# A change to a kernel

A Trainium2 kernel in raw Bass. Each change is traced through the code before it is run; then its result is given, and at the end why.

## The inputs

From the reference program:

~~~python
D_MODEL = 1024
BATCH = 1
SEQ = 1024
DEPTH = 2
CHUNK = 64
CONV_W = 4
EPS = 1e-6
F32 = jnp.float32
GDN_HEADS = 4
GDN_DK = 128
GDN_DV = 128
GDN_W = GDN_HEADS * GDN_DV
SSD_HEADS = 16
SSD_P = 64
SSD_N = 128
SSD_GROUPS = 2
SSD_W = SSD_HEADS * SSD_P
RET_HEADS = 4
RET_DK = 128
RET_DV = 128
RET_W = RET_HEADS * RET_DV
ROPE_BASE = 10000.0
MIX_W = GDN_W + SSD_W + RET_W
GDN_SIZES = [GDN_HEADS * GDN_DK, GDN_HEADS * GDN_DK, GDN_W, GDN_W, GDN_HEADS, GDN_HEADS]
SSD_SIZES = [SSD_W, SSD_GROUPS * SSD_N, SSD_GROUPS * SSD_N, SSD_W, SSD_HEADS]
RET_SIZES = [RET_HEADS * RET_DK, RET_HEADS * RET_DK, RET_W, RET_W]
IN_SIZES = GDN_SIZES + SSD_SIZES + RET_SIZES
N_IN = sum(IN_SIZES)
GDN_CONV_CH = 2 * GDN_HEADS * GDN_DK + GDN_W
SSD_CONV_CH = SSD_W + 2 * SSD_GROUPS * SSD_N
kernel_name = "hybrid_gdn_ssd_retention_parallel_groups"
_drawn_inputs = setup_inputs
def setup_inputs(seed: int = 0) -> dict:
    key = jax.random.key(seed)
    ks = jax.random.split(key, 16)
    nrm = jax.random.normal
    def inv_softplus_dt(k, shape):
        dt = jnp.exp(jax.random.uniform(k, shape, F32, np.log(1e-3), np.log(1e-1)))
        return dt + jnp.log(-jnp.expm1(-dt))
    return {
        "x": nrm(ks[0], (BATCH, SEQ, D_MODEL), F32),
        "pre_norm": 1.0 + 0.05 * nrm(ks[1], (DEPTH, D_MODEL), F32),
        "post_norm": 1.0 + 0.05 * nrm(ks[2], (DEPTH, D_MODEL), F32),
        "w_in": nrm(ks[3], (DEPTH, D_MODEL, N_IN), F32) * D_MODEL ** -0.5,
        "gdn_conv": nrm(ks[4], (DEPTH, CONV_W, GDN_CONV_CH), F32) * CONV_W ** -0.5,
        "gdn_A_log": jnp.log(jax.random.uniform(ks[5], (DEPTH, GDN_HEADS), F32, 1.0, 16.0)),
        "gdn_dt_bias": inv_softplus_dt(ks[6], (DEPTH, GDN_HEADS)),
        "gdn_norm": 1.0 + 0.05 * nrm(ks[7], (DEPTH, GDN_DV), F32),
        "ssd_conv": nrm(ks[8], (DEPTH, CONV_W, SSD_CONV_CH), F32) * CONV_W ** -0.5,
        "ssd_conv_b": 0.02 * nrm(ks[9], (DEPTH, SSD_CONV_CH), F32),
        "ssd_A_log": jnp.log(jax.random.uniform(ks[10], (DEPTH, SSD_HEADS), F32, 1.0, 16.0)),
        "ssd_dt_bias": inv_softplus_dt(ks[11], (DEPTH, SSD_HEADS)),
        "ssd_D": 1.0 + 0.1 * nrm(ks[12], (DEPTH, SSD_HEADS), F32),
        "ssd_norm": 1.0 + 0.05 * nrm(ks[13], (DEPTH, SSD_W), F32),
        "ret_norm": 1.0 + 0.05 * nrm(ks[14], (DEPTH, RET_DV), F32),
        "w_out": nrm(ks[15], (DEPTH, MIX_W, D_MODEL), F32) * MIX_W ** -0.5,
    }
def setup_inputs(seed=0):
    import zlib
    import numpy as np
    out = dict(_drawn_inputs(seed))
    spreads = {}
    factors = {'gdn_norm': 2.947, 'ret_norm': 3.054, 'ssd_conv_b': 3.076}
    for name, (base, spread) in spreads.items():
        noise = np.random.default_rng([zlib.crc32(name.encode()), seed]).standard_normal(out[name].shape)
        drawn = base * np.exp(spread * noise) if base else spread * noise
        out[name] = __import__('jax').numpy.asarray(drawn.astype(out[name].dtype))
    for name, factor in factors.items():
        out[name] = (out[name] * factor).astype(out[name].dtype)
    return out
~~~

## The kernel

This version passes the check below. Parts that the changes do not touch are left out, as marked.

~~~python
from contextlib import ExitStack
import numpy as np
import concourse.bass as bass
from concourse import mybir
ALU = mybir.AluOpType
ACT = mybir.ActivationFunctionType
F32 = mybir.dt.float32
F32R = mybir.dt.float32r
P = 128
D, SEQ, DEPTH = 1024, 1024, 2
HALF = 512
NT = HALF // P
KD = D // P
PARTS = DEPTH * SEQ // HALF
EPS = 1e-6
GH, SH, RH = 4, 16, 4
SG, SP = 2, 64
HG = SH // SG
DK = 128
NDEC = GH + SH
NSM = GH + NDEC
LEVELS = 7
TAPS = 4
GROUPS = 4
PC = 256
N_GDN_PC, N_GZ, N_BC, N_SZ, N_SX, N_RET = 6, 2, 2, 2, 2, 8
PIECES = ([("gz", 0)] + [("gdn", i) for i in range(4)] + [("gz", 1)] + [("gdn", i) for i in range(4, N_GDN_PC)]
# ... lines 28 to 30 left out
AT = {piece: i for i, piece in enumerate(PIECES)}
W_RING = 2
Q = KD
SBUF = 224 * 1024 - 1
UNITS = D // PC
SLOTS = 2
MIX_BANKS = (2, 3, 4, 5, 6)
LAM = [1.0 - 2.0 ** (-5.0 - h) for h in range(RH)]
C_ID, C_UP, C_LOW, C_ONE, C_PW = 0, 128, 256, 384, 512
C_PW2 = C_PW + 8
C_ZERO = C_PW2 + 8
C_LEV = C_ZERO + 4
C_DM = C_LEV + LEVELS * 128
C_QD = C_DM + RH * 128
C_KD = C_QD + RH * 128
C_END = C_KD + RH
ROPE = NT * (DK // 2 + DK)
Q_CONV, Q_BIAS, Q_PRE, Q_MIX = 0, 96, 108, 116
Q_END = Q_MIX + 16
R_A, R_DT, R_D, R_END = 0, NDEC, 2 * NDEC, 2 * NDEC + SH
# ... lines 51 to 110 left out
    def add(step, *needs):
        out.append((step, needs))
# ... lines 113 to 154 left out
def make_plan():
    mix = [s for p in range(PARTS) for s in mixing_steps(p)]
    front = front_steps()
    plan, at, outs, tail = [], {}, [], []
    clock = {"pe": 0, "act": 0, "dve": 0, "pool": 0, "port": 0, "dma": 0, "table": None}
    def run(engine, work, *after, shared=False):
        begin = max([clock[engine], clock["port"] if shared else 0] + [at.get(e, 0) for e in after])
        clock[engine] = begin + work
        if shared:
            clock["port"] = begin + work - 100
        return clock[engine] + 60
    def act(work, *after, table=None):
        if table and table != clock["table"]:
            clock["table"] = table
            work += TABLE
        return run("act", work, *after)
    def dma(work, *after):
        return run("dma", work, *after) + 1700
    def load_piece(n, after=()):
        for half in range(2):
            at["w_in", n, half] = dma(MB if n // len(PIECES) % 2 else MB // 2, *after)
    def needs(step):
# ... lines 177 to 191 left out
            return [("small", p)]
        if k == "small2":
            return [("small_turn", p)]
        if k == "out":
            return [("mixT", p, r[0], 2 * r[2] + 1), ("unit", out_no(step))]
        if k == "split_out":
            return [("raw", out_no(step))]
        if k in ("gdn_decay", "gdn_turn"):
            return [("small2", p) if k == "gdn_decay" else ("silu", 24 * p + 3 * r[0] + 2)]
        if k == "gdn_x0":
            return [("xt", p, r[0])]
        if k == "gdn_p":
            return [("x", p, *r)]
        if k == "gdn_xx":
            return [("pp", p, *r), ("xt", p, *r)]
        if k == "gdn_s":
            return [("state", p, r[0], r[1] - 1), ("kq", p, r[0])] if r[1] else [("kq", p, r[0])]
        if k == "gdn_v":
            return [("resid", p, *r), ("xt", p, r[0], LEVELS), ("vb", p, r[0])]
        if k == "gdn_o":
# ... lines 212 to 253 left out
    def play(step):
        k, p = step[:2]
        r = step[2:]
        after = needs(step)
        pe = lambda w: run("pe", w, *after, "banks")
        dve = lambda w, *e: run("dve", w, *e)
        both = lambda w, *e: run("dve", w, *e, shared=True)
        pool = lambda w, *e: run("pool", w, *e, shared=True)
        def mark(name, time):
            at[name] = time
        def put(name, time, engine, work):
            at["_"] = time
            at[name] = run(engine, work, "_")
# ... lines 267 to 341 left out
            mark("n", act(1100, "n"))
            dve(900, "n")
            mark("n", dve(900, "n"))
            mark("rstd", pool(1640, "n"))
            mark(("kdc", p, r[0]), dve(640))
        elif k == "gdn_gram":
            mark("n", pe(8 * LINE))
            mark("a", dve(1100, "n", ("et", p, r[0])))
            mark("n", both(700, "a"))
            mark(("xt", p, r[0]), both(640, "n"))
            mark(("kq", p, r[0]), pool(1400))
            dve(640)
        elif k == "gdn_x0":
            mark("n", pe(4 * TURN))
            mark(("x", p, r[0], 1), act(560, "n"))
            mark(("xt", p, r[0], 1), 0)
            mark(("vb", p, r[0]), dve(900, "rstd"))
        elif k == "gdn_p":
            h, lv = r
            mark("n", pe(4 * LINE))
            mark(("pp", p, h, lv), dve(640, "n"))
            if lv > 1:
                after = []
                mark("n", pe(4 * TURN))
                mark(("xt", p, h, lv), act(560, "n"))
        elif k == "gdn_xx":
            h, lv = r
            mark("n", pe(4 * LINE))
            mark(("x", p, h, lv + 1) if lv < LEVELS - 1 else ("xt", p, h, LEVELS), dve(640, "n"))
        elif k == "gdn_s":
            mark("n", pe(LINE) + 100)
# ... lines 373 to 386 left out
        elif k in ("gdn_fin2", "ret_fin2"):
# ... lines 388 to 400 left out
            dve(640, "n")
        elif k == "x_turn":
            for c in range(NT):
                mark("n", pe(4 * TURN) + 100)
                mark(("xt_ssd", p, r[0], c), act(500, "n"))
        elif k == "ssd_l":
            mark("n", pe(8 * TURN))
            mark("x", both(600))
            pool(1050, "x")
            mark("n", dve(1250, "n"))
            mark(("ssd_diff", p, *r), both(700, "n"))
        elif k == "ssd_exp":
            mark(("ssd_exp", p, *r), act(1060, *after, table="exp"))
        elif k == "ssd_mask":
            mark(("ssd_lg", p, *r), both(1200, *after))
        elif k == "ssd_y":
            g, c = r
            mark("z", pe(4 * LINE))
            mark("y", pe(8 * LINE))
            mark("w", pe(4 * LINE))
# ... lines 421 to 472 left out
    def bank_due(step):
        tags = [tag for pool, tag in bank_uses(step) if pool == "mix"]
        times = []
        for j, tag in enumerate(tags):
            n = len(held) + j - len(MIX_BANKS)
            if 0 <= n < len(held):
                times.append(at.get(("emptied", held[n]), FAR) - 440 * j)
        return max(times, default=0)
# ... lines 481 to 495 left out
        for chain, s in side_steps(step):
# ... lines 497 to 526 left out
    def due(step):
        return max([at.get(e, 0) for e in needs(step)] + [bank_due(step)])
    mix_at = front_at = apart = 0
    while mix_at < len(mix) or front_at < len(front) or outs or turns or any(sides.values()):
# ... lines 531 to 540 left out
        step = mix[mix_at] if mix_at < len(mix) and known(mix[mix_at]) else None
# ... lines 542 to 545 left out
        front_needs = [n for n in front[front_at][1] if n not in done] if front_at < len(front) else [None]
        wait = due(step) - now if step else OUT_WAIT + 1
        late = not front_needs and due(front[front_at][0]) > now + LATE
        stuck = any(n and n[0] not in ("split", "rescale") for n in front_needs) or front_at == len(front)
        unit = outs[0] if outs and ("small", smalls) in done and (outs[0][1] % 2 or ("split_out", *outs[0][1:4]) in done) else None
        if unit and due(unit) <= now + NEAR and (late or stuck or wait > OUT_WAIT and apart >= APART):
            emit(outs.pop(0))
            apart = 0
# ... lines 554 to 557 left out
        elif front_needs and front_needs[0] and front_needs[0][0] in ("split", "rescale"):
            chain = sides["split" if front_needs[0][0] == "split" else "scale"]
            emit(chain.pop(0))
        else:
            later = [x for x in (step, side, unit, *turns[:1], *([] if front_needs else [front[front_at][0]])) if x and known(x)]
            later = [due(x) for x in later if due(x) < FAR]
            assert later, (mix[mix_at:mix_at + 1], front[front_at:front_at + 1], front_needs)
            clock["pe"] = max(now + 1, min(later))
    return plan
def emptied_by_act(step, tag):
    k = step[0]
    return (k in ("small", "small2", "gdn_x0", "x_turn") or k == "gdn_p" and tag != step
            or (k, tag[-1]) in (("gdn_turn", "q"), ("gdn_s", "q"), ("bc_turn", 0), ("ret_turn", "k")))
def half_after(p, i, half):
    return ("proj", p, i + half, 1 - half, Q - 1)
OUT_WAIT = 2500
LATE = 1000
SPLIT_FROM = 7
APART = 10
NEAR = 300
FAR = 1e12
SLICE, LINE, TURN, UNIT, TABLE, MB = 705, 224, 109, 24 * 119, 1283, 3200
TAIL = (PARTS * GROUPS - 1) * UNITS
def out_no(step):
    return (step[1] * GROUPS + step[2]) * UNITS + step[3]
def unit_split_no(u):
    return u - GROUPS * UNITS * ((u // (GROUPS * UNITS) + 1) // 2)
def split_no(n):
    return n - len(PIECES) * ((n // len(PIECES) + 1) // 2)
def loads_done(n):
    return sum(32 if m // len(PIECES) % 2 else 16 for m in range(n % W_RING, n + 1, W_RING))
def kept_done(n):
    return sum(32 for m in range(n % W_RING, n + 1, W_RING) if m // len(PIECES) % 2 == 0)
def slot_of(p, i, half):
    kind = PIECES[i][0]
    if kind == "gdn":
        return 10 * p + (2 * PIECES[i][1] + half) // 3
    if kind == "sx":
        return 10 * p + 4 + PIECES[i][1]
    if kind == "ret":
        return 10 * p + 6 + PIECES[i][1] // 2
    return None
def slot_reader(n):
    p, j = divmod(n, 10)
    if j < 4:
        return ("gdn_gram", p, j)
    if j < 6:
        return ("x_turn", p, j - 4)
    return ("ret_o", p, j - 6, NT - 1)
def gate_of(p, i):
    kind = PIECES[i][0]
    return {"gz": 4 * p, "sz": 4 * p + 1 + (PIECES[i][1] if kind == "sz" else 0), "ret": 4 * p + 3}.get(kind)
def frees(p, i, half):
    need = []
    n = slot_of(p, i, half)
    if n is not None and n >= SLOTS:
        need.append(slot_reader(n - SLOTS))
    g = gate_of(p, i)
    if g is not None and g >= 2:
        need.append(("mix_turn", (g - 2) // 4, (g - 2) % 4))
    if PIECES[i][0] == "bc" and p:
        need.append(("ssd_y", p - 1, SG - 1, NT - 1))
    return need
def no_state(step):
    return step[1] % 2 == 0 and step[3] == 0
def bank_uses(step):
    k = step[0]
    if k == "norm":
        return [("mix", (*step, j)) for j in range(2)]
    if k in ("small", "small_turn", "small2", "gdn_decay", "gdn_x0", "gdn_xx", "gdn_v"):
        return [("mix", step)]
    if k == "gdn_p":
        return [("mix", step)] + [("mix", (*step, "t"))] * (step[3] > 1)
    if k == "proj":
        return [("proj", step[:4])] if step[4] == 0 else []
    if k == "out":
        return [("mix", step)]
    if k == "gdn_turn":
        return [("mix", (*step, j)) for j in "kqv"]
    if k == "gdn_s":
        return [] if no_state(step) else [("mix", (*step, j)) for j in "kq"]
    if k == "gdn_gram":
# ... lines 640 to 659 left out
def hybrid_kernel(nc, x, w_in, w_small, w_out, cons, rope, pars, rows, post_norm, out):
# ... lines 661 to 669 left out
    x1 = nc.dram_tensor("x_mid", (SEQ, D), F32, kind="Internal").ap()
    wo_split = nc.dram_tensor("wo_split", (GROUPS * UNITS, 2, P, 4 * PC), F32, kind="Internal").ap()
    w_split = nc.dram_tensor("w_split", (len(PIECES), 2, P, KD * PC), F32, kind="Internal").ap()
    with ExitStack() as ctx:
        def sb(name, *shape, dtype=F32):
            return ctx.enter_context(nc.sbuf_tensor(name, [P, *shape], dtype))
        def sem(name):
            return ctx.enter_context(nc.semaphore(name))
        ps = ctx.enter_context(nc.psum_tensor("ps", [P, 8, 512], F32))
# ... lines 679 to 720 left out
        X, XT, PP, bT0, kr, kdc, vb, bT1, aT, att, qr = (wk[:, i] for i in range(11))
# ... lines 722 to 725 left out
        gT = flat[:, 512:1024].rearrange("p (c n) -> p c n", c=NT)
        xt = flat[:, 1024:3072].rearrange("p (c n) -> p c n", c=NT)
        xdt1, xw1 = flat[:, 3072:3584], flat[:, 3584:4096]
        LGs = (flat[:, 4096:5120], flat[:, 5120:6144])
# ... lines 730 to 737 left out
        small = flat[:, 3072:3072 + NT * NSM].rearrange("p (t n) -> p t n", t=NT)
# ... lines 739 to 747 left out
        tail_in = [sem(f"last_unit_loaded{i}") for i in range(UNITS)]
        x_in = [sem(f"x_loaded{i}") for i in range(4)]
        last_in = [sem(f"x_last_loaded{i}") for i in range(NT)]
        pars_in, later = sem("pars_loaded"), sem("later_consts_loaded")
        xf_in = sem("xf_loaded")
        x_stored = [sem(f"x_stored{t}") for t in range(NT)]
        rope_in, post_in = sem("rope_loaded"), sem("post_loaded")
        act_step, dve_step, pool_step = sem("act_step"), sem("dve_step"), sem("pool_step")
        names = ["nega_ready", "x_squares", "x_rstd", "x_normed", "sm_abs", "sm_exp", "sm_beta_exp", "sm_decays",
                 "conv_begun", "conv_done", "silu_done", "gdn_k_squares", "gdn_sums", "gdn_rstd", "gdn_diff", "gdn_exp", "gdn_et", "gdn_xt", "gdn_kq", "o_gated",
                 "gdn_used", "o_squares", "o_mean", "o_rstd", "o_mixed", "ssd_diff", "ssd_exp", "ssd_lg", "ssd_xdt", "ssd_xw", "ssd_xd",
                 "ssd_state", "ssd_ygated", "ssd_squares", "ssd_chunk_squares", "ssd_mean", "ssd_rstd", "ssd_mixed", "ret_rot", "ret_sum", "ret_kd",
                 "gdn_state", "ret_state", "f_squares", "f_rstd", "f_done",
                 "states_clear", "w_hi_ready", "w_lo_ready", "wsm_hi_ready", "wsm_lo_ready",
                 "wo_hi_ready", "wo_lo_ready", "mix_hi"]
        S = {n: sem(n) for n in names}
        ident = con[:, C_ID:C_ID + P]
        upper = con[:, C_UP:C_UP + P]
        lower = con[:, C_LOW:C_LOW + P]
# ... lines 767 to 769 left out
        def bank(tag):
            return ps[:, bank_of[tag], :]
        def bank4(tag, n=NT):
            return bank(tag).rearrange("p (c n) -> p c n", c=n)
        def wait_filled(eng, tag):
            eng.wait_ge(filled[bank_of[tag]], use_of[tag] + 1)
        def wait_emptied(eng, tag):
            eng.wait_ge(emptied[bank_of[tag]], use_of[tag] + 1)
        def empty(ins, tag):
            ins.then_inc(emptied[bank_of[tag]], 1)
        def over_rows(a, n=NT):
            return a.unsqueeze(1).broadcast_to([P, n, a.shape[1]])
        def over_cols(a, m=P):
            return a.unsqueeze(2).broadcast_to([P, a.shape[1], m])
# ... lines 784 to 838 left out
        def ssd_before(s):
            m = NT * (SG * s[1] + s[2]) + s[3] - 1
            return ("ssd_y", m // (NT * SG), m // NT % SG, m % NT)
        def slot_wait(eng, n):
            if n is None or n < SLOTS:
                return
            r = slot_reader(n - SLOTS)
            if r[0] == "gdn_gram":
                wait_filled(eng, (*r, 1))
                eng.wait_ge(S["gdn_kq"], GH * r[1] + r[2] + 1)
            elif r[0] == "x_turn":
                wait_filled(eng, (*r, NT - 1))
            else:
                wait_filled(eng, r)
        def gate_wait(eng, G):
            if G >= 2:
                wait_filled(eng, ("mix_turn", (G - 2) // 4, (G - 2) % 4, NT - 1))
        def x_rows(p, t):
            r = (p % 2) * HALF + t * P
            return (x if p < 2 else x1)[r:r + P, :]
        def tail_parts(u):
            at = (slice(None), u // 2, slice(u % 2 * 4 * PC, (u % 2 + 1) * 4 * PC))
            return w_hi[at], w_lo[at]
        def kept_units(n):
            return sum(units[m][0] == "out" and units[m][1] % 2 == 0 for m in range(n % 2, n + 1, 2))
# ... lines 864 to 949 left out
        def loaded_unit(eng, u):
            n = unit_no[u]
            eng.wait_ge(wo_in[n % 2], 16 * (n // 2 + 1))
        def wsm_parts(p):
            r, n = unit_no["small", p] % 2, KD * NSM
            return wo[:, r, 0:n], wo_parts[:, r, 0:n], wo_parts[:, r, n:2 * n]
        @block.tensor
        def _(pe):
            last_use = {}
            def opened(tag):
                if use_of[tag]:
                    pe.wait_ge(emptied[bank_of[tag]], use_of[tag])
                return bank(tag)
            def close(ins, tag):
                ins.then_inc(filled[bank_of[tag]], 1)
            def mm(o, a, b, start=True, stop=True):
                return nc.tensor.matmul(o, a, b, start=start, stop=stop)
            def turn(o, a):
                return nc.tensor.transpose(o, a, ident)
            pe.wait_ge(loaded, 16)
            for s in plan:
# ... lines 971 to 989 left out
                elif k == "small_turn":
                    wait_emptied(pe, ("small", p))
                    b = opened(s)
                    for t in range(NT):
# ... lines 994 to 1058 left out
                elif k == "gdn_decay":
                    h = s[2]
                    wait_emptied(pe, ("small2", p))
                    b = opened(s)
                    for c in range(NT):
                        i = turn(b[:, c * P:(c + 1) * P], cum[:, c, h:h + 1].broadcast_to([P, P]))
                    close(i, s)
                elif k == "gdn_turn":
                    h = s[2]
                    n = 10 * p + h
                    pe.wait_ge(S["silu_done"], 24 * p + 3 * h + 3)
                    for name in "kqv":
                        j = "qkv".index(name)
# ... lines 1072 to 1076 left out
                elif k == "gdn_gram":
                    h = s[2]
                    own = slot[:, (10 * p + h) % SLOTS, :]
                    for j in range(2):
                        tag = (*s, j)
                        b = opened(tag)
                        for c in range(NT):
                            i = mm(b[:, c * P:(c + 1) * P], own[:, HALF + c * P:HALF + (c + 1) * P],
                                   own[:, (1 - j) * HALF + c * P:(1 - j) * HALF + (c + 1) * P])
                        close(i, tag)
                elif k == "gdn_x0":
                    h = s[2]
                    pe.wait_ge(S["gdn_xt"], GH * p + h + 1)
                    b = opened(s)
                    for c in range(NT):
                        i = turn(b[:, c * P:(c + 1) * P], XT[:, c, :])
                    close(i, s)
                elif k == "gdn_p":
                    h, lv = s[2], s[3]
                    wait_emptied(pe, ("gdn_x0", p, h) if lv == 1 else ("gdn_xx", p, h, lv - 1))
                    b = opened(s)
                    for c in range(NT):
                        i = mm(b[:, c * P:(c + 1) * P], aT[:, c, :], X[:, c, :])
                    close(i, s)
                    if lv > 1:
                        tag = (*s, "t")
                        b = opened(tag)
                        for c in range(NT):
                            i = turn(b[:, c * P:(c + 1) * P], X[:, c, :])
                        close(i, tag)
                elif k == "gdn_xx":
                    h, lv = s[2], s[3]
                    wait_emptied(pe, ("gdn_p", p, h, lv))
                    if lv > 1:
                        wait_emptied(pe, ("gdn_p", p, h, lv, "t"))
                    b = opened(s)
                    for c in range(NT):
                        if lv < LEVELS - 1:
                            i = mm(b[:, c * P:(c + 1) * P], XT[:, c, :], PP[:, c, :])
                        else:
                            i = mm(b[:, c * P:(c + 1) * P], PP[:, c, :], XT[:, c, :])
                    close(i, s)
                elif k == "gdn_s" and not no_state(s):
                    h, c = s[2:]
                    if c:
                        wait_emptied(pe, ("gdn_o", p, h, c - 1))
                    pe.wait_ge(S["gdn_kq"], GH * p + h + 1)
                    for name, src in (("k", kr), ("q", qr)):
                        tag = (*s, name)
                        close(mm(opened(tag)[:, 0:P], src[:, c, :], st_g[:, h, :]), tag)
                elif k == "gdn_v":
                    h, c = s[2:]
                    wait_emptied(pe, ("gdn_xx", p, h, LEVELS - 1))
                    if no_state(s):
                        wait_emptied(pe, ("gdn_turn", p, h, "v"))
# ... lines 1132 to 1134 left out
                elif k == "gdn_o":
                    h, c = s[2:]
                    oo = ("gdn_oo", p, h)
                    if c == 0:
                        opened(oo)
                        wait_emptied(pe, ("gdn_gram", p, h, 1))
                        wait_emptied(pe, ("gdn_turn", p, h, "k"))
                    wait_emptied(pe, ("gdn_v", p, h, c))
                    b = opened(s)[:, 0:P]
                    close(mm(b, kdc[:, c, :], vhat[:, c % 2, :]), s)
# ... lines 1145 to 1147 left out
                elif k == "mix_turn":
                    G = 4 * p + s[2]
# ... lines 1150 to 1159 left out
                elif k == "bc_turn":
                    pe.wait_ge(S["silu_done"], 24 * p + 16)
                    g = s[2]
                    tag = (*s, 0)
# ... lines 1164 to 1172 left out
                elif k == "x_turn":
                    g = s[2]
                    n = 10 * p + 4 + g
                    pe.wait_ge(S["silu_done"], 24 * p + 20 + 4 * g)
                    for c in range(NT):
                        tag = (*s, c)
# ... lines 1179 to 1191 left out
                elif k == "ssd_y":
# ... lines 1193 to 1201 left out
                    close(mm(b, bc[:, 2 + g, c * P:(c + 1) * P], st_s[:, g, :]), tag)
                    pe.wait_ge(S["ssd_lg"], m + 1)
                    pe.wait_ge(S["ssd_xdt"], m + 1)
                    LG = LGs[m % 2]
# ... lines 1206 to 1254 left out
        def _(dve):
            n_step = [0]
            def chain(ins):
                n_step[0] += 1
                ins.then_inc(dve_step, 1)
                dve.wait_ge(dve_step, n_step[0])
            tt, ts, stt = nc.vector.tensor_tensor, nc.vector.tensor_scalar, nc.vector.scalar_tensor_tensor
            def clear_states():
                nc.vector.memset(st_s[:].rearrange("p a b -> p (a b)"), 0.0).then_inc(S["states_clear"], 1)
            def mean_eps(src, dst, width, name):
                ts(dst, src, 1.0 / width, EPS, ALU.mult, ALU.add).then_inc(S[name], 1)
            def masked_gram(m, c):
                dve.wait_ge(S["ssd_exp"], m + 1)
                L3 = LGs[m % 2].rearrange("p (h n) -> p h n", h=HG)
                tt(L3, L3, over_rows(gT[:, c, :], HG), ALU.mult).then_inc(S["ssd_lg"], 1)
            conv_at = None
            chain(nc.vector.memset(sm_t[:].rearrange("p a b -> p (a b)"), 0.0))
            clear_states()
            dve.wait_ge(loaded, 16)
            dve.wait_ge(pars_in, 16 * (1 + DEPTH))
            for s in plan:
                k, p = s[0], s[1]
                l, first_half = p // 2, p % 2 == 0
                if k == "norm":
# ... lines 1279 to 1289 left out
                elif k == "small_turn":
# ... lines 1291 to 1315 left out
                    chain(nc.vector.reciprocal(beta[:], beta[:]))
                    tt(dg[:], dt[:], over_rows(nega[:, l, :]), ALU.mult).then_inc(S["sm_decays"], 1)
                elif k == "proj":
                    i, half, q = s[2], s[3], s[4]
                    tag = s[:4]
                    if conv_at is not None:
# ... lines 1322 to 1326 left out
                        if j == 1 and not odd:
                            dve.wait_ge(S["conv_begun"], n + 1)
                        elif j > 1 and not odd:
                            dve.wait_ge(S["conv_done"], (TAPS - 1) * n + j - 1)
                        if j >= 1 and not odd:
                            stt(o, r[:, j:j + HALF], w[:, j:j + 1], o, ALU.mult, ALU.add).then_inc(S["conv_done"], 1)
                        if q == Q - 1:
                            conv_at = None
# ... lines 1335 to 1364 left out
                elif k == "gdn_decay":
# ... lines 1366 to 1368 left out
                    wait_emptied(dve, s)
                    ts(et[:, h], et[:, h], 0.0, None, ALU.min).then_inc(S["gdn_diff"], 1)
                elif k == "gdn_turn":
                    h = s[2]
                    n = GH * p + h
                    own = sc[:, n % 2]
                    if n:
                        dve.wait_ge(S["gdn_rstd"], n)
                    dve.wait_ge(S["gdn_k_squares"], n + 1)
                    chain(nc.vector.tensor_reduce(gss[:, 0:4], junk[:, 1, :].rearrange("p (c n) -> p c n", c=NT),
                                                  mybir.AxisListType.X, ALU.add))
                    chain(ts(gss[:, 0:4], gss[:, 0:4], EPS, None, ALU.add))
                    chain(nc.vector.reciprocal(own[:, 0, :], gss[:, 0:4]))
                    wait_emptied(dve, ("small2", p))
                    chain(tt(own[:, 0, :], own[:, 0, :], beta[:, :, h], ALU.mult))
                    ts(own[:, 1, :], own[:, 0, :], -1.0, None, ALU.mult)
                    tag = (*s, "q")
                    wait_emptied(dve, tag)
                    chain(nc.vector.tensor_reduce(gss[:, 4:8], junk[:, 0, :].rearrange("p (c n) -> p c n", c=NT),
                                                  mybir.AxisListType.X, ALU.add))
                    ts(gss[:, 4:8], gss[:, 4:8], EPS, None, ALU.add).then_inc(S["gdn_sums"], 1)
                    tag = (*s, "k")
                    empty(tt(kdc, bank4(tag), over_cols(dec[:, 1, :, h]), ALU.mult), tag)
                elif k == "gdn_gram":
# ... lines 1393 to 1395 left out
                    if n == 0:
                        dve.wait_ge(later, 16 * DEPTH)
                    dve.wait_ge(S["gdn_et"], n + 1)
                    tag = (*s, 0)
                    wait_filled(dve, tag)
                    for c in range(NT):
                        ins = stt(aT[:, c, :], bank4(tag)[:, c, :], own[:, 0, c:c + 1], et[:, h, c, :], ALU.mult, ALU.mult)
                    empty(ins, tag)
                    wait_emptied(dve, tag)
                    chain(tt(XT, aT, over_rows(con[:, C_LEV:C_LEV + P]), ALU.mult))
                    tt(XT, XT, over_rows(ident), ALU.add).then_inc(S["gdn_xt"], 1)
                    tag = (*s, 1)
                    wait_filled(dve, tag)
                    empty(tt(att, bank4(tag), et[:, h], ALU.mult), tag)
                elif k == "gdn_x0":
                    h = s[2]
                    n = GH * p + h
                    own = sc[:, n % 2]
                    dve.wait_ge(S["gdn_rstd"], n + 1)
                    tag = ("gdn_turn", p, h, "v")
                    wait_filled(dve, tag)
                    empty(tt(vb, bank4(tag), over_cols(rs[:, 0:4]), ALU.mult), tag)
                    chain(ts(own[:, 2, :], rs[:, 4:8], DK ** -0.5, None, ALU.mult))
                    chain(tt(own[:, 3, :], own[:, 2, :], own[:, 2, :], ALU.mult))
                elif k == "gdn_xx":
                    h, lv = s[2], s[3]
                    wait_filled(dve, s)
                    if lv < LEVELS - 1:
                        wait_emptied(dve, ("gdn_x0", p, h) if lv == 1 else ("gdn_xx", p, h, lv - 1))
                        empty(tt(X, X, bank4(s), ALU.subtract), s)
                    else:
                        wait_emptied(dve, ("gdn_p", p, h, lv, "t"))
                        empty(tt(XT, XT, bank4(s), ALU.subtract), s)
                elif k == "gdn_p":
                    wait_filled(dve, s)
                    if s[3] == 1 and s[2]:
                        dve.wait_ge(S["o_gated"], GH * p + s[2])
                        dve.wait_ge(S["o_squares"], 8 * p + s[2])
                    mask = con[:, C_LEV + s[3] * P:C_LEV + (s[3] + 1) * P]
                    empty(tt(PP, bank4(s), over_rows(mask), ALU.mult), s)
                elif k == "gdn_s":
                    h, c = s[2:]
                    if no_state(s):
                        chain(nc.vector.memset(oq[:, c, :], 0.0))
# ... lines 1440 to 1459 left out
                elif k == "gdn_fin1":
# ... lines 1461 to 1467 left out
                    g = gate[:, 4 * p % 2, :, h * P:(h + 1) * P]
                    tt(g, g, oq, ALU.mult).then_inc(S["o_gated"], 1)
                elif k == "gdn_fin2":
                    h = s[2]
# ... lines 1472 to 1478 left out
                elif k == "gdn_fin3":
# ... lines 1480 to 1483 left out
                    g = gate[:, 4 * p % 2, :, h * P:(h + 1) * P]
                    dve.wait_ge(S["o_gated"], GH * p + h + 1)
                    tt(g, g, over_cols(ss[:, 6:10]), ALU.mult).then_inc(S["o_mixed"], 1)
                elif k == "ret_fin2":
# ... lines 1488 to 1533 left out
                elif k == "ssd_y":
                    g, c = s[2:]
                    m = NT * (SG * p + g) + c
                    G = 4 * p + 1 + g
# ... lines 1538 to 1565 left out
                elif k == "ssd_l":
# ... lines 1567 to 1570 left out
                    v8 = lambda a: a.rearrange("p (h n) -> p h n", h=HG)
                    wait_emptied(dve, ("x_turn", p, g, c))
                    if m >= 2:
                        dve.wait_ge(S["ssd_xw"], m - 1)
                        wait_filled(dve, (*ssd_before(ssd_before(s)), "y"))
                    tt(v8(xdt[m % 2]), v8(xt[:, c, :]), per_head(dt[:, c, heads]), ALU.mult).then_inc(S["ssd_xdt"], 1)
                    for j in range(2):
                        tag = (*s, j)
                        wait_filled(dve, tag)
                        own = slice(GH + HG * g + 4 * j, GH + HG * g + 4 * j + 4)
                        empty(tt(LGs[m % 2][:, j * 512:(j + 1) * 512].rearrange("p (h n) -> p h n", h=4), bank4(tag),
                                 over_cols(cum[:, c, own]), ALU.subtract), tag)
                    wait_emptied(dve, tag)
                    ts(LGs[m % 2], LGs[m % 2], 0.0, None, ALU.min).then_inc(S["ssd_diff"], 1)
                elif k == "ssd_mask":
                    g, c = s[2:]
                    m = NT * (SG * p + g) + c
                    wait_emptied(dve, ("bc_turn", p, g, 1))
                    masked_gram(m, c)
                elif k == "ret_turn":
                    h = s[2]
                    tag = (*s, "q")
                    wait_filled(dve, tag)
# ... lines 1594 to 1620 left out
        def _(act):
            A = nc.scalar.activation
            n_step = [0]
            def chain(ins):
                n_step[0] += 1
                ins.then_inc(act_step, 1)
                act.wait_ge(act_step, n_step[0])
            silu_at = None
            junk_read = []
            def square_into_junk(read_by):
                if junk_read:
                    act.wait_ge(*junk_read.pop())
                junk_read.append(read_by)
# ... lines 1634 to 1637 left out
            for s in plan:
# ... lines 1639 to 1646 left out
                elif k == "rescale":
                    n = NT * p + s[2]
                    act.wait_ge(S["x_rstd"], n + 1)
                    A(x_tile(n), x_tile(n), ACT.Copy, scale=xrs[:, n % 2:n % 2 + 1]).then_inc(S["x_normed"], 1)
                elif k == "small":
                    if p == 0:
# ... lines 1653 to 1657 left out
                elif k == "small_turn":
                    act.wait_ge(S["sm_abs"], p + 1)
                    A(sm_t[:, 1, :], sm_t[:, 5, :], ACT.Exp, scale=-1.0).then_inc(S["sm_exp"], 1)
                    A(beta[:], small[:, :, 0:GH], ACT.Exp, scale=-1.0).then_inc(S["sm_beta_exp"], 1)
                elif k == "split":
                    n, j = len(PIECES) * p + s[2], s[3]
# ... lines 1664 to 1671 left out
                elif k == "mix_turn":
                    for t in range(NT):
                        tag = (*s, t)
                        wait_filled(act, tag)
                        A(mixT_hi[:, :, t * P:(t + 1) * P], bank4(tag), ACT.Copy).then_inc(S["mix_hi"], 1)
                elif k == "split_out":
                    u = ("out", *s[1:])
# ... lines 1679 to 1686 left out
                    for kk in range(4):
                        at = slice(kk * PC, (kk + 1) * PC)
                        q = Q_MIX + 4 * s[2] + kk
                        A(wo_hi[:, at], wo[:, r, at], ACT.Copy, scale=par[:, l, q:q + 1]).then_inc(S["wo_hi_ready"], 1)
                elif k == "split_small":
                    loaded_unit(act, ("small", p))
                    w, _, hi = wsm_parts(p)
                    A(hi, w, ACT.Copy).then_inc(S["wsm_hi_ready"], 1)
                elif k == "small2":
                    wait_filled(act, s)
                    A(cum[:].rearrange("p t n -> p (t n)"), bank(s)[:, 0:NT * NDEC], ACT.Copy)
                    empty(A(dec[:].rearrange("p j t n -> p (j t n)"), bank(s)[:, 0:3 * NT * NDEC], ACT.Exp), s)
                elif k == "proj" and s[4] == Q - 1:
# ... lines 1700 to 1706 left out
                    if mt:
                        n, m, dst = mt
                        if n >= 2:
                            act.wait_ge(S["conv_done"], (TAPS - 1) * (n - 1))
                        if m == 0 and p:
                            act.wait_ge(S["ret_sum"], 2 * RH * p)
# ... lines 1713 to 1722 left out
                        else:
                            ins = A(dst, raw[:, n % 2, 0:HALF], ACT.Copy, scale=w0)
                        ins.then_inc(S["conv_begun"], 1)
                        silu_at = (n, dst)
                    elif kind in ("gz", "sz"):
                        j = PIECES[i][-1]
                        G = gate_of(p, i)
# ... lines 1730 to 1732 left out
                    elif PIECES[i][1] % 2:
                        h = PIECES[i][1] // 2
                        G = gate_of(p, i)
# ... lines 1736 to 1741 left out
                    if silu_of is not None:
                        n, was = silu_of
                        act.wait_ge(S["conv_done"], (TAPS - 1) * (n + 1))
                        A(was, was, ACT.Silu).then_inc(S["silu_done"], 1)
                elif k == "gdn_decay":
                    act.wait_ge(S["gdn_diff"], GH * p + s[2] + 1)
                    A(et[:, s[2]], et[:, s[2]], ACT.Exp).then_inc(S["gdn_exp"], 1)
                elif k == "gdn_turn":
                    h = s[2]
                    n = GH * p + h
                    square_into_junk((S["gdn_sums"], n + 1))
                    tag = (*s, "k")
                    wait_filled(act, tag)
                    A(junk[:, 1, :], bank(tag), ACT.Square).then_inc(S["gdn_k_squares"], 1)
                    tag = (*s, "q")
                    wait_filled(act, tag)
                    empty(A(junk[:, 0, :], bank(tag), ACT.Square), tag)
                elif k == "gdn_x0":
                    wait_filled(act, s)
                    empty(A(X, bank4(s), ACT.Copy), s)
                elif k == "gdn_p" and s[3] > 1:
                    tag = (*s, "t")
                    wait_filled(act, tag)
                    empty(A(XT, bank4(tag), ACT.Copy), tag)
                elif k == "gdn_s" and not no_state(s):
                    h, c = s[2:]
                    tag = (*s, "q")
                    wait_filled(act, tag)
                    empty(A(oq[:, c, :], bank(tag)[:, 0:P], ACT.Copy, scale=dec[:, 0, c, h:h + 1]), tag)
                elif k == "gdn_fin1":
# ... lines 1772 to 1787 left out
                elif k == "x_turn":
                    g = s[2]
                    if g == 0:
                        act.wait_ge(S["o_gated"], GH * (p + 1))
                        act.wait_ge(S["o_squares"], 8 * p + GH)
                    if SG * p + g:
# ... lines 1794 to 1799 left out
                elif k == "ssd_exp":
                    g, c = s[2:]
                    m = NT * (SG * p + g) + c
                    LG = LGs[m % 2]
                    act.wait_ge(S["ssd_diff"], m + 1)
                    A(LG, LG, ACT.Exp).then_inc(S["ssd_exp"], 1)
                elif k == "ssd_norm1":
                    n = SG * p + s[2]
                    G = 4 * p + 1 + s[2]
# ... lines 1809 to 1815 left out
                elif k == "ssd_norm3":
                    n = SG * p + s[2]
                    G = 4 * p + 1 + s[2]
# ... lines 1819 to 1822 left out
                elif k == "ret_turn":
# ... lines 1824 to 1832 left out
                    if (p, h) == (0, 0):
                        act.wait_ge(later, 16 * DEPTH)
                    A(rkd, v[:, :, 1, :], ACT.Copy, scale=con[:, C_KD + h:C_KD + h + 1]).then_inc(S["ret_kd"], 1)
                elif k == "squares":
                    t = s[2]
# ... lines 1838 to 1844 left out
        def _(pool):
            tt, ts = nc.gpsimd.tensor_tensor, nc.gpsimd.tensor_scalar
            n_step = [0]
            def chain(ins):
                n_step[0] += 1
                ins.then_inc(pool_step, 1)
                pool.wait_ge(pool_step, n_step[0])
            pool.wait_ge(loaded, 16)
            for s in plan:
# ... lines 1854 to 1862 left out
                elif k == "gdn_decay":
                    h = s[2]
                    pool.wait_ge(S["gdn_exp"], GH * p + h + 1)
                    tt(et[:, h], et[:, h], over_rows(upper), ALU.mult).then_inc(S["gdn_et"], 1)
                elif k == "gdn_turn":
                    n = GH * p + s[2]
                    pool.wait_ge(S["gdn_sums"], n + 1)
                    if n:
                        wait_emptied(pool, ("gdn_turn", (n - 1) // GH, (n - 1) % GH, "v"))
                    tt(rs[:, 0:8], gss[:, :], pw2, ALU.pow).then_inc(S["gdn_rstd"], 1)
                elif k == "gdn_gram":
                    h = s[2]
                    if h:
                        wait_filled(pool, ("gdn_s", p, h - 1, NT - 1, "q"))
                    elif p:
                        wait_filled(pool, ("ret_o", p - 1, RH - 1, NT - 1))
                    pool.wait_ge(S["silu_done"], 24 * p + 3 * h + 3)
                    own = slot[:, (10 * p + h) % SLOTS, :]
                    nc.gpsimd.tensor_copy(kr.rearrange("p c n -> p (c n)"), own[:, HALF:2 * HALF])
                    nc.gpsimd.tensor_copy(qr.rearrange("p c n -> p (c n)"), own[:, 0:HALF]).then_inc(S["gdn_kq"], 1)
                elif k in ("gdn_fin2", "ret_fin2"):
                    n = 8 * p + 4 * (k == "ret_fin2") + s[2]
# ... lines 1885 to 1934 left out
def kernel(**inputs):
# ... lines 1936 to 1972 left out
    args = [nc.dram_tensor(k, v.shape, mybir.dt.from_np(v.dtype), kind="ExternalInput").ap() for k, v in arrays.items()]
    out = nc.dram_tensor("out_0", (SEQ, D), F32, kind="ExternalOutput").ap()
# ... lines 1975 to 1978 left out
~~~

## The check

Each version is built for the chip and then run in the instruction-level simulator with its race detector on. The run must end, and the outputs must be finite and agree with the reference within bounds. A version can fail by a data race, a semaphore race, a deadlock, NaN or inf, wrong values, a read of memory that it has not written, or a refusal by the build. The simulator fills memory that was never written with NaN and refuses most reads of bytes that still belong to an earlier tile. The race detector takes semaphore waits and drains, with what follows from them, as order. Queue order serves between TensorE's matmuls and transposes, except in the row-tile case below; on another engine it does not order a compute instruction's write after an earlier compute instruction's read, whatever the distance. It also counts as data races, when nothing orders them, two engines on one PSUM bank and 32-partition quadrant, reads included; two matmuls from different row tiles of one tiling mode into one bank and quadrant; and two Pool instructions in which different Q7 cores both read or both write the same 16 partitions, the cores being counted from each operand's start partition. A wait on an engine's compute instruction covers its earlier compute instructions. Most reads of SBUF or PSUM bytes last written under another tensor's name are refused, padding included.

## Change 1, to the kernel above

~~~diff
--- before.py
+++ after.py
@@ -198,8 +198,6 @@
             return [("raw", out_no(step))]
         if k in ("gdn_decay", "gdn_turn"):
             return [("small2", p) if k == "gdn_decay" else ("silu", 24 * p + 3 * r[0] + 2)]
-        if k == "gdn_x0":
-            return [("xt", p, r[0])]
         if k == "gdn_p":
             return [("x", p, *r)]
         if k == "gdn_xx":
@@ -348,19 +346,19 @@
             mark("n", pe(8 * LINE))
             mark("a", dve(1100, "n", ("et", p, r[0])))
             mark("n", both(700, "a"))
-            mark(("xt", p, r[0]), both(640, "n"))
+            mark(("xt", p, r[0], 1), both(640, "n"))
+            mark(("x", p, r[0], 1), dve(600))
             mark(("kq", p, r[0]), pool(1400))
             dve(640)
         elif k == "gdn_x0":
-            mark("n", pe(4 * TURN))
-            mark(("x", p, r[0], 1), act(560, "n"))
-            mark(("xt", p, r[0], 1), 0)
             mark(("vb", p, r[0]), dve(900, "rstd"))
         elif k == "gdn_p":
             h, lv = r
+            if 1 < lv < LEVELS - 1:
+                mark(("xt", p, h, lv), dve(600, *after))
             mark("n", pe(4 * LINE))
             mark(("pp", p, h, lv), dve(640, "n"))
-            if lv > 1:
+            if lv == LEVELS - 1:
                 after = []
                 mark("n", pe(4 * TURN))
                 mark(("xt", p, h, lv), act(560, "n"))
@@ -407,8 +405,7 @@
             mark("n", pe(8 * TURN))
             mark("x", both(600))
             pool(1050, "x")
-            mark("n", dve(1250, "n"))
-            mark(("ssd_diff", p, *r), both(700, "n"))
+            mark(("ssd_diff", p, *r), dve(1250, "n"))
         elif k == "ssd_exp":
             mark(("ssd_exp", p, *r), act(1060, *after, table="exp"))
         elif k == "ssd_mask":
@@ -566,7 +563,7 @@
     return plan
 def emptied_by_act(step, tag):
     k = step[0]
-    return (k in ("small", "small2", "gdn_x0", "x_turn") or k == "gdn_p" and tag != step
+    return (k in ("small", "small2", "x_turn") or k == "gdn_p" and tag != step
             or (k, tag[-1]) in (("gdn_turn", "q"), ("gdn_s", "q"), ("bc_turn", 0), ("ret_turn", "k")))
 def half_after(p, i, half):
     return ("proj", p, i + half, 1 - half, Q - 1)
@@ -624,10 +621,10 @@
     k = step[0]
     if k == "norm":
         return [("mix", (*step, j)) for j in range(2)]
-    if k in ("small", "small_turn", "small2", "gdn_decay", "gdn_x0", "gdn_xx", "gdn_v"):
+    if k in ("small", "small_turn", "small2", "gdn_decay", "gdn_xx", "gdn_v"):
         return [("mix", step)]
     if k == "gdn_p":
-        return [("mix", step)] + [("mix", (*step, "t"))] * (step[3] > 1)
+        return [("mix", step)] + [("mix", (*step, "t"))] * (step[3] == LEVELS - 1)
     if k == "proj":
         return [("proj", step[:4])] if step[4] == 0 else []
     if k == "out":
@@ -754,7 +751,7 @@
         rope_in, post_in = sem("rope_loaded"), sem("post_loaded")
         act_step, dve_step, pool_step = sem("act_step"), sem("dve_step"), sem("pool_step")
         names = ["nega_ready", "x_squares", "x_rstd", "x_normed", "sm_abs", "sm_exp", "sm_beta_exp", "sm_decays",
-                 "conv_begun", "conv_done", "silu_done", "gdn_k_squares", "gdn_sums", "gdn_rstd", "gdn_diff", "gdn_exp", "gdn_et", "gdn_xt", "gdn_kq", "o_gated",
+                 "conv_begun", "conv_done", "silu_done", "gdn_k_squares", "gdn_sums", "gdn_rstd", "gdn_diff", "gdn_exp", "gdn_et", "gdn_xt", "gdn_turned", "gdn_kq", "o_gated",
                  "gdn_used", "o_squares", "o_mean", "o_rstd", "o_mixed", "ssd_diff", "ssd_exp", "ssd_lg", "ssd_xdt", "ssd_xw", "ssd_xd",
                  "ssd_state", "ssd_ygated", "ssd_squares", "ssd_chunk_squares", "ssd_mean", "ssd_rstd", "ssd_mixed", "ret_rot", "ret_sum", "ret_kd",
                  "gdn_state", "ret_state", "f_squares", "f_rstd", "f_done",
@@ -1084,21 +1081,17 @@
                             i = mm(b[:, c * P:(c + 1) * P], own[:, HALF + c * P:HALF + (c + 1) * P],
                                    own[:, (1 - j) * HALF + c * P:(1 - j) * HALF + (c + 1) * P])
                         close(i, tag)
-                elif k == "gdn_x0":
-                    h = s[2]
-                    pe.wait_ge(S["gdn_xt"], GH * p + h + 1)
-                    b = opened(s)
-                    for c in range(NT):
-                        i = turn(b[:, c * P:(c + 1) * P], XT[:, c, :])
-                    close(i, s)
                 elif k == "gdn_p":
                     h, lv = s[2], s[3]
-                    wait_emptied(pe, ("gdn_x0", p, h) if lv == 1 else ("gdn_xx", p, h, lv - 1))
+                    if lv == 1:
+                        pe.wait_ge(S["gdn_xt"], GH * p + h + 1)
+                    else:
+                        wait_emptied(pe, ("gdn_xx", p, h, lv - 1))
                     b = opened(s)
                     for c in range(NT):
                         i = mm(b[:, c * P:(c + 1) * P], aT[:, c, :], X[:, c, :])
                     close(i, s)
-                    if lv > 1:
+                    if lv == LEVELS - 1:
                         tag = (*s, "t")
                         b = opened(tag)
                         for c in range(NT):
@@ -1107,8 +1100,10 @@
                 elif k == "gdn_xx":
                     h, lv = s[2], s[3]
                     wait_emptied(pe, ("gdn_p", p, h, lv))
-                    if lv > 1:
+                    if lv == LEVELS - 1:
                         wait_emptied(pe, ("gdn_p", p, h, lv, "t"))
+                    elif lv > 1:
+                        pe.wait_ge(S["gdn_turned"], (LEVELS - 3) * (GH * p + h) + lv - 1)
                     b = opened(s)
                     for c in range(NT):
                         if lv < LEVELS - 1:
@@ -1266,7 +1261,7 @@
             def masked_gram(m, c):
                 dve.wait_ge(S["ssd_exp"], m + 1)
                 L3 = LGs[m % 2].rearrange("p (h n) -> p h n", h=HG)
-                tt(L3, L3, over_rows(gT[:, c, :], HG), ALU.mult).then_inc(S["ssd_lg"], 1)
+                stt(L3, L3, 1.0, over_rows(gT[:, c, :], HG), ALU.min, ALU.mult).then_inc(S["ssd_lg"], 1)
             conv_at = None
             chain(nc.vector.memset(sm_t[:].rearrange("p a b -> p (a b)"), 0.0))
             clear_states()
@@ -1403,7 +1398,8 @@
                     empty(ins, tag)
                     wait_emptied(dve, tag)
                     chain(tt(XT, aT, over_rows(con[:, C_LEV:C_LEV + P]), ALU.mult))
-                    tt(XT, XT, over_rows(ident), ALU.add).then_inc(S["gdn_xt"], 1)
+                    chain(tt(XT, XT, over_rows(ident), ALU.add))
+                    nc.vector.transpose(X.rearrange("p c n -> p (c n)"), XT.rearrange("p c n -> p (c n)")).then_inc(S["gdn_xt"], 1)
                     tag = (*s, 1)
                     wait_filled(dve, tag)
                     empty(tt(att, bank4(tag), et[:, h], ALU.mult), tag)
@@ -1421,12 +1417,16 @@
                     h, lv = s[2], s[3]
                     wait_filled(dve, s)
                     if lv < LEVELS - 1:
-                        wait_emptied(dve, ("gdn_x0", p, h) if lv == 1 else ("gdn_xx", p, h, lv - 1))
+                        if lv == 1:
+                            dve.wait_ge(S["gdn_xt"], GH * p + h + 1)
                         empty(tt(X, X, bank4(s), ALU.subtract), s)
                     else:
                         wait_emptied(dve, ("gdn_p", p, h, lv, "t"))
                         empty(tt(XT, XT, bank4(s), ALU.subtract), s)
                 elif k == "gdn_p":
+                    if 1 < s[3] < LEVELS - 1:
+                        wait_emptied(dve, ("gdn_xx", *s[1:3], s[3] - 1))
+                        nc.vector.transpose(XT.rearrange("p c n -> p (c n)"), X.rearrange("p c n -> p (c n)")).then_inc(S["gdn_turned"], 1)
                     wait_filled(dve, s)
                     if s[3] == 1 and s[2]:
                         dve.wait_ge(S["o_gated"], GH * p + s[2])
@@ -1581,7 +1581,7 @@
                         empty(tt(LGs[m % 2][:, j * 512:(j + 1) * 512].rearrange("p (h n) -> p h n", h=4), bank4(tag),
                                  over_cols(cum[:, c, own]), ALU.subtract), tag)
                     wait_emptied(dve, tag)
-                    ts(LGs[m % 2], LGs[m % 2], 0.0, None, ALU.min).then_inc(S["ssd_diff"], 1)
+                    dve.sem_inc(S["ssd_diff"], 1)
                 elif k == "ssd_mask":
                     g, c = s[2:]
                     m = NT * (SG * p + g) + c
@@ -1756,10 +1756,7 @@
                     tag = (*s, "q")
                     wait_filled(act, tag)
                     empty(A(junk[:, 0, :], bank(tag), ACT.Square), tag)
-                elif k == "gdn_x0":
-                    wait_filled(act, s)
-                    empty(A(X, bank4(s), ACT.Copy), s)
-                elif k == "gdn_p" and s[3] > 1:
+                elif k == "gdn_p" and s[3] == LEVELS - 1:
                     tag = (*s, "t")
                     wait_filled(act, tag)
                     empty(A(XT, bank4(tag), ACT.Copy), tag)
~~~

### Trace

1. The hunks in order.
 - `needs`, `play`: the planner drops the `gdn_x0` need, marks `("x", p, h, 1)` in `gdn_gram`, and adds DVE time at `gdn_p`. The `ssd_l` cost shrinks.
 - `emptied_by_act`, `bank_uses`: `gdn_x0` holds no PSUM bank. The `"t"` bank remains only at level 6.
 - `names`: adds `gdn_turned`.
 - PE: the `gdn_x0` block goes. `gdn_p` level 1 waits on `gdn_xt`, and PE turns X only at level 6. `gdn_xx` at levels 2 to 5 waits on `gdn_turned`.
 - DVE `masked_gram`: `tt` becomes `stt` with `min 1.0`, then mult by `gT`.
 - DVE `gdn_gram`: a chained add, then a Vector transpose XT to X carrying `gdn_xt`.
 - DVE `gdn_xx`: waits changed. DVE `gdn_p`: a transpose X to XT at levels 2 to 5.
 - DVE `ssd_l`: the clamp of `LGs[m % 2]` at 0 goes, and `dve.sem_inc` replaces its increment.
 - ACT: the `gdn_x0` copy goes, and the `gdn_p` copy stays at level 6 only.

2. Can the planner still place every step? `gdn_x0` now has no printed need and an empty tag list, so `bank_due` returns `default=0` and `due` is 0. `gdn_p` level 1 needs `("x", p, h, 1)`, which `gdn_gram` marks. Level 2 needs `("x", p, h, 2)`, marked by `gdn_xx` level 1. `gdn_xx` level 1 needs `("xt", p, h, 1)`, also from the gram. Levels 2 to 5 find `("xt", p, h, lv)` in the new `mark`, and level 6 in the PE branch. `emit` and `known` are left out in part. The printed names are all produced.

3. Does a 32×32 transpose give the right matrix? By the Trainium skill's VectorE page, the DVE transposes 32×32 blocks independently, not the full 128×128. `LEVELS = 7` and 128 = 2^7. The constants for the masks are left out, but the seven-level doubling gives diagonal blocks of 2 in XT after the level-0 mask plus `ident`. On entering level lv, X has blocks of size 2^lv: 4 at level 2 and 32 at level 5. Each lies inside one aligned 32×32 diagonal block, and the other blocks are zero. Viewed as [128, 512], each c covers four column blocks, so c boundaries align at multiples of 128. At level 6 the block is 64 wide, too large for this transpose, and there `if lv == LEVELS - 1` still uses PE. The values hold. Both operands are SBUF and have the same shape.

4. Is X free when the gram writes it? For head h > 0, its last readers are the PE matmul and PE turn of `gdn_p` level 6. DVE `gdn_xx` level 6 has `wait_emptied(dve, ("gdn_p", p, h, lv, "t"))`, and ACT empties that only after the PE turn. For head 0 of a later part, `wait_filled(dve, tag)` of the new gram covers earlier PE work. `dve.wait_ge(S["gdn_et"], n + 1)` comes from Pool, which waited on ACT's `gdn_exp`, so earlier accesses of both are covered too. The mapping of `flat` is left out, but a shared byte there would be under these waits.

5. Read after write on DVE in the gram: `chain(tt(XT, XT, over_rows(ident), ALU.add))` waits before the transpose reads XT. The transpose increments `gdn_xt` on completion. PE level 1 waits for 4p + h + 1, which covers aT, XT and X. DVE `gdn_xx` level 1 waits for the same value before it rewrites X. Ordered.

6. Middle levels, with lv = 2 for p = 0, h = 0. DVE waits for `gdn_xx` level 1 to be emptied, so X is complete; that step's `wait_filled` also means PE has finished reading XT. The transpose writes XT and `gdn_turned` reaches 1. PE `gdn_xx` waits for 4·0 + 2 − 1 = 1. At lv = 5 it waits for 4. Head 1 begins with 4·1 + 1 = 5, and part 1 head 0 with 17. `LEVELS - 3 = 4` matches levels 2, 3, 4 and 5.

7. Can DVE subtract into X while its own transpose reads X? The `gdn_xx` result is filled only after PE passed the `gdn_turned` wait, and DVE waits for that fill. At levels 2 to 5 the removed self-wait in `gdn_xx` is present earlier, in `gdn_p`. At level 6 ACT writes XT after the `"t"` turn is filled. PE had already run `gdn_xx` level 5, its last XT reader, having waited for DVE's level-5 write. No cycle appears: DVE's transpose needs only the previous level.

8. Do the bank counts follow? The opened, filled and emptied sites for `gdn_x0` all disappear together with its tag. The `"t"` sites use `LEVELS - 1` in `bank_uses`, PE and ACT alike. DVE waits on `"t"` only in the level-6 branch. Closed.

9. `dve.sem_inc(S["ssd_diff"], 1)`: can this sequencer increment run ahead of the subtraction? The Trainium skill's PSUM page warns that a trailing nop does not signal completion. Here `wait_emptied(dve, tag)` stands directly before it, with `tag` being j = 1, and `empty(tt(...), tag)` increments on completion. A wait on that instruction covers j = 0. ACT therefore starts with LG fully written. Both `ssd_diff` and its wait at m + 1 have one increment per m.

10. What values does ACT now read? LG is one cum broadcast along the row minus `cum[:, c, own]`, for all 128×128 pairs. Both triangles are present. cum is a running sum of `dg = dt * nega`, which is negative. On the side that the causal mask discards, the difference is positive. The removed `ALU.min` with 0.0 bounded it; `A(LG, LG, ACT.Exp)` now takes it raw.

11. How large does it get? `ssd_A_log` gives A from 1 to 16, and the bias corresponds to dt0 from 0.001 to 0.1. With a unit-variance projection, softplus gives a mean near 1.6·dt0 for small dt0. Over 128 rows the span is about 205·A·dt0. With A = 12 and dt0 = 0.06 it is about 148. fp32 exp overflows above 88.7, so A·dt0 above about 0.43 suffices. Roughly one head in eight meets that, and there are 32 over two layers. An exp result of +inf in LG is close to certain.

12. Does the infinity reach the output? `stt(L3, L3, 1.0, over_rows(gT...), ALU.min, ALU.mult)` first takes min(inf, 1) = 1, then multiplies by `gT`. On the kept side exp is at most 1 up to rounding, so min leaves it. Algebraically min(exp(z), 1) = exp(min(z, 0)), and no inf·0 arises. The final outputs would be finite and right. The infinity nevertheless exists in SBUF between the ACT exp and the DVE min, and a non-finite value on the way counts if the simulator inspects instruction results. No printed line shows that inspection being off.

13. Other neighbours: `masked_gram` is still gated by `ssd_exp` at m + 1, both its inputs are SBUF, and PE reads LG after `ssd_lg`. No race appears there.

14. Weighing: the transpose rewrite closes on `gdn_xt`, `gdn_turned` and the 32-wide block argument, and the bank counts agree. The one substantive exposure is the lost clamp, giving +inf in LG during an early SSD chunk on any schedule. The later min repairs the result, so a check of final outputs alone would let it pass. The forecast is a non-finite intermediate at `ssd_exp`, with a pass almost as likely.

Verdict before the run: it produces NaN or inf (chance of passing: 46 in 100).

### Result

The version produced NaN or inf.

~~~text
NonfiniteError: dt.float32@wk_set+4096:[[6144, 128], [1, 1024]]_acted has 2906 nonfinite elements, 2.21710205078125%
~~~

## Trying a fix

Steps 10 to 12 found it: `wk_set+4096`, 1024 wide, fits `LGs[0]`, and `_acted` points to the `ssd_exp` activation; 2906 elements are nonfinite. A repair must bound `LGs[m % 2]` before the exp. The printed `gdn_decay` keeps its clamp.

~~~diff
--- before.py
+++ after.py
@@ -1582,5 +1582,5 @@
                                  over_cols(cum[:, c, own]), ALU.subtract), tag)
                     wait_emptied(dve, tag)
-                    dve.sem_inc(S["ssd_diff"], 1)
+                    ts(LGs[m % 2], LGs[m % 2], 0.0, None, ALU.min).then_inc(S["ssd_diff"], 1)
                 elif k == "ssd_mask":
                     g, c = s[2:]
~~~

The clamp runs after both subtractions have completed, and its own completion raises `ssd_diff` once per m, so ACT takes the exp of values at most 0. The later min with 1.0 becomes harmless. The planner does not count the restored pass, which can only misjudge timing. The remaining risk is a fault in the Vector transposes, such as a left-out alias of X, but their waits and block sizes hold, so a pass is likely. Chance of passing: 88 in 100.

The patched version passed the check.

The run confirms that the exp no longer produces the refused values and that no further fault stops the check; the patched version was not run on a chip. The patch cures the overflow where it arises. It gives up the change's saving of one DVE pass in `ssd_l`, and leaves `ALU.min` with 1.0 in `masked_gram` redundant. Clamping inside the subtraction, per head, might be another place, but was not tried.

## Why change 1 failed

The deciding rule is the check's: NaN or inf in an activation's result fails, and the message shows that activation results are inspected. Before the change, `ts(LGs[m % 2], LGs[m % 2], 0.0, None, ALU.min)` kept every argument of the exp at or below 0, also on the side that `gT` masks out. A bound in `masked_gram` acts only after the activation's result has been refused.

On a chip, by the code's arithmetic, min(+inf, 1) is 1 before the multiply, so no inf·0 arises and the outputs should stay right. Likely only the checker objects (not run on a chip).

The trace in hindsight. The forecast was right, and steps 10 to 12 decided it. The estimates recount: 128 × 1.6 is about 205, and 88.7 / 205 is about 0.43. The open doubt in step 12, "if the simulator inspects instruction results", is settled: it does. The patched version keeps the transposes and the `gdn_turned` waits, so the conclusions of steps 3 to 8 are borne out in the simulator. Step 2 rested on `emit` and `known`, partly left out, and step 3 on mask constants not printed. The trace named no second fault.

To carry over. When a clamp before an exp is replaced by a bound after it, work out the largest argument over the masked-out elements too: equal final values do not help where the check refuses a non-finite intermediate.
